# A change to a kernel

A Trainium2 kernel in Tile. Each change is traced through the code before it is run; then its result is given, and at the end why.

## The inputs

From the reference program:

~~~python
D_MODEL = 1024
BATCH = 1
SEQ = 256
DEPTH = 2
CHUNK = 64
MEM_LEN = 256
HEAD_GROUP = 64
A_WIDTH = 384
B_WIDTH = 320
C_WIDTH = 320
MIX_WIDTH = A_WIDTH + B_WIDTH + C_WIDTH
N_MIX_GROUPS = MIX_WIDTH // HEAD_GROUP
C_GROUPS = C_WIDTH // HEAD_GROUP
A_KERNEL = 31
B_KERNEL = 3
GMLP_BLOCK = 128
PROJ_WIDTH = 2 * A_WIDTH + 3 * B_WIDTH + 2 * C_WIDTH
X_HEADS = 4
X_HEAD_DIM = D_MODEL // X_HEADS
D_FF = 2816
N_EXPERTS = 8
TOP_K = 2
D_EXPERT = 3584
N_DENSE = (DEPTH + 1) // 2
N_MOE = DEPTH // 2
EPS = 1e-6
kernel_name = "hybrid_conv_gmlp_moe_encoder"
_drawn_inputs = setup_inputs
def setup_inputs(seed: int = 0) -> dict:
    key = jax.random.key(seed)
    ks = jax.random.split(key, 32)
    f32 = jnp.float32
    def nrm(k, shape, scale):
        return jax.random.normal(k, shape, f32) * scale
    def gain(k, shape):
        return 1.0 + 0.02 * jax.random.normal(k, shape, f32)
    return {
        "x": nrm(ks[0], (BATCH, SEQ, D_MODEL), 1.0),
        "mem": nrm(ks[1], (BATCH, MEM_LEN, D_MODEL), 1.0),
        "norm_mix_g": gain(ks[2], (DEPTH, D_MODEL)),
        "w_in": nrm(ks[3], (DEPTH, D_MODEL, PROJ_WIDTH), D_MODEL ** -0.5),
        "conv_a_w": nrm(ks[4], (DEPTH, A_KERNEL, A_WIDTH), A_KERNEL ** -0.5),
        "conv_a_b": nrm(ks[5], (DEPTH, A_WIDTH), 0.02),
        "ln_a_g": gain(ks[6], (DEPTH, A_WIDTH)),
        "ln_a_b": nrm(ks[7], (DEPTH, A_WIDTH), 0.02),
        "conv_b_w": nrm(ks[8], (DEPTH, B_KERNEL, B_WIDTH), B_KERNEL ** -0.5),
        "ln_c_g": gain(ks[9], (DEPTH, C_WIDTH)),
        "ln_c_b": nrm(ks[10], (DEPTH, C_WIDTH), 0.02),
        "gmlp_ws": nrm(ks[11], (DEPTH, C_GROUPS, GMLP_BLOCK, GMLP_BLOCK), GMLP_BLOCK ** -0.5),
        "gmlp_b": 1.0 + nrm(ks[12], (DEPTH, C_GROUPS, GMLP_BLOCK), 0.1),
        "mix_out_g": gain(ks[13], (DEPTH, MIX_WIDTH)),
        "w_mix_out": nrm(ks[14], (DEPTH, MIX_WIDTH, D_MODEL), MIX_WIDTH ** -0.5),
        "norm_x_g": gain(ks[15], (DEPTH, D_MODEL)),
        "norm_mem_g": gain(ks[16], (DEPTH, D_MODEL)),
        "w_xq": nrm(ks[17], (DEPTH, D_MODEL, D_MODEL), D_MODEL ** -0.5),
        "w_xkv": nrm(ks[18], (DEPTH, D_MODEL, 2 * D_MODEL), D_MODEL ** -0.5),
        "w_xo": nrm(ks[19], (DEPTH, D_MODEL, D_MODEL), D_MODEL ** -0.5),
        "norm_ffn_g": gain(ks[20], (DEPTH, D_MODEL)),
        "ffn_w_gate": nrm(ks[21], (N_DENSE, D_MODEL, D_FF), D_MODEL ** -0.5),
        "ffn_w_up": nrm(ks[22], (N_DENSE, D_MODEL, D_FF), D_MODEL ** -0.5),
        "ffn_w_down": nrm(ks[23], (N_DENSE, D_FF, D_MODEL), D_FF ** -0.5),
        "moe_router": nrm(ks[24], (N_MOE, D_MODEL, N_EXPERTS), D_MODEL ** -0.5),
        "moe_w_gate": nrm(ks[25], (N_MOE, N_EXPERTS, D_MODEL, D_EXPERT), D_MODEL ** -0.5),
        "moe_w_up": nrm(ks[26], (N_MOE, N_EXPERTS, D_MODEL, D_EXPERT), D_MODEL ** -0.5),
        "moe_w_down": nrm(ks[27], (N_MOE, N_EXPERTS, D_EXPERT, D_MODEL), D_EXPERT ** -0.5),
        "norm_final_g": gain(ks[28], (D_MODEL,)),
    }
def setup_inputs(seed=0):
    import zlib
    import numpy as np
    out = dict(_drawn_inputs(seed))
    spreads = {}
    factors = {'ln_c_g': 3.771,
     'ln_c_b': 3.247,
     'norm_x_g': 8.0,
     'norm_mem_g': 3.846,
     'norm_final_g': 7.483,
     'norm_ffn_g': 3.169}
    for name, (base, spread) in spreads.items():
        noise = np.random.default_rng([zlib.crc32(name.encode()), seed]).standard_normal(out[name].shape)
        drawn = base * np.exp(spread * noise) if base else spread * noise
        out[name] = __import__('jax').numpy.asarray(drawn.astype(out[name].dtype))
    for name, factor in factors.items():
        out[name] = (out[name] * factor).astype(out[name].dtype)
    return out
~~~

## The kernel

This version passes the check below. Parts that the changes do not touch are left out, as marked.

~~~python
import contextlib
import numpy as np
import concourse.bass as bass
from concourse import mybir
F32 = mybir.dt.float32
F32R = mybir.dt.float32r
BF16 = mybir.dt.bfloat16
I32 = mybir.dt.int32
AF = mybir.ActivationFunctionType
OP = mybir.AluOpType
AX = mybir.AxisListType
P = 128
D = 1024
S = 256
NT = S // P
KC = D // P
AW, BW, CW = 384, 320, 320
AK, BK = 31, 3
HEADS = 4
FF = 2816
NE = 8
FE = 3584
EPS = 1e-6
RSQRT_SEED = 1597463007.0
C_MIX, C_X, C_MEM, C_FFN, C_OUT = 0, 8, 16, 24, 32
C_AW, C_AB, C_BW, C_GB = 40, 133, 136, 145
NCC = 150
KORD = [6, 7, 4, 5, 3, 0, 1, 2]
ORDER = ["6 b s k a k 6 k m g 9 k r k k t x 8 k 8 k v1000 v",
         "6 b s k a k 6 k m g 9 k r k k t 8 k v1000 v"]
TAPS = [(3, 3, 2), (3, 3, 2)]
SPL = [(j * 512, min(512, FF - j * 512)) for j in range((FF + 511) // 512)]
R_BUFS = 18
M_BUFS = 5
SPLIT_BUFS = 5
SPLIT_AHEAD = 3
SMALL_BUFS = 24
def trunk(tc, x, mem, wa, wb, wc, wl0, wk1, wl1, wff, wmoe, cc, tk, moec, ident_d, gfin, out):
    nc = tc.nc
    PE, ACT, DVE = nc.tensor, nc.scalar, nc.vector
    with contextlib.ExitStack() as c:
        c.enter_context(tc.manual_schedule())
        cp = c.enter_context(tc.tile_pool(name="cp", bufs=1))
        rp = c.enter_context(tc.tile_pool(name="rp", bufs=R_BUFS))
        mp = c.enter_context(tc.tile_pool(name="mp", bufs=M_BUFS))
        hp = c.enter_context(tc.tile_pool(name="hp", bufs=SPLIT_BUFS))
        sp = c.enter_context(tc.tile_pool(name="sp", bufs=SMALL_BUFS))
        pp = c.enter_context(tc.tile_pool(name="pp", bufs=8, space=bass.MemoryType.PSUM))
        n_ = [0]
        def nm(s):
            n_[0] += 1
            return f"{s}{n_[0]}"
        def R(shape, dt=F32, s="r"):
            return rp.tile(shape, dt, name=nm(s), tag="r")
        def M(shape, dt=F32, s="m"):
            return mp.tile(shape, dt, name=nm(s), tag="m")
        def T(shape, dt=F32):
            return sp.tile(shape, dt, name=nm("t"), tag="t")
        def mm(s="mm"):
            return pp.tile([P, 512], F32, name=nm(s), tag="mm")
        h = [cp.tile([P, D], F32, name=f"h{t}") for t in range(NT)]
        ident = cp.tile([P, P], F32, name="ident")
        cct = cp.tile([P, 2 * NCC], F32, name="cct")
        warm = sp.tile([P, 1], F32, name="warm", tag="t")
        nc.gpsimd.memset(warm, 0.0)
        def table(f):
            ACT.activation(warm, warm, f)
        table(AF.Sigmoid)
        nc.sync.dma_start(out=h[0], in_=x[0:P, :])
        nc.sync.dma_start(out=ident, in_=ident_d)
        nc.sync.dma_start(out=cct, in_=cc)
        nc.sync.dma_start(out=h[1], in_=x[P:S, :])
        def col(l, i, n=1):
            return cct[:, l * NCC + i:l * NCC + i + n]
        bg = []
        def pop(n):
            while n and bg:
                q = bg.pop(0)
                q.pop(0)()
                if q:
                    bg.append(q)
                n -= 1
        class Stream:
            def __init__(self, srcs, ahead):
                self.src = srcs
                self.parts = [(i, j, w, f) for i, (_, n, w, f) in enumerate(srcs) for j in range(n)]
                self.ahead = ahead
                self.raw, self.split, self.nd, self.ns, self.i = {}, {}, 0, 0, 0
            def dma(self, upto):
                while self.nd < min(upto, len(self.src)):
                    a, n, w, _ = self.src[self.nd]
                    r = R([P, n * w], s="w")
                    if self.nd:
                        nc.sync.dma_start(out=r, in_=a)
                    else:
                        for j in range(n):
                            nc.sync.dma_start(out=r[:, j * w:(j + 1) * w], in_=a[:, j * w:(j + 1) * w])
                    self.raw[self.nd] = r
                    self.nd += 1
            def do_split(self):
                c, j, w, full = self.parts[self.ns]
                self.dma(c + 1)
                r = self.raw[c][:, j * w:(j + 1) * w]
                if full:
                    self.split[self.ns] = r
                    self.ns += 1
                    self.dma(c + self.ahead)
                    return
                hi = hp.tile([P, w], F32R, name=nm("hi"), tag="hi")
                lo = hp.tile([P, w], F32R, name=nm("lo"), tag="lo")
                ACT.activation(hi, r, AF.Copy)
                DVE.tensor_tensor(lo, r, hi.bitcast(F32), op=OP.subtract)
                self.split[self.ns] = (hi, lo)
                self.ns += 1
                self.dma(c + self.ahead)
            def get(self, held=0):
                i = self.i
                while self.ns < min(i + 1 + SPLIT_AHEAD, i - held + SPLIT_BUFS, len(self.parts)):
                    self.do_split()
                self.i += 1
                return self.split.pop(i)
            def many(self, n):
                return [self.get(held=j) for j in range(n)]
        def mm3(ps, ah, al, bh, bl, start, stop):
            PE.matmul(ps, ah, bh, start=start, stop=False)
            PE.matmul(ps, ah, bl, start=False, stop=False)
            PE.matmul(ps, al, bh, start=False, stop=stop)
        def tok(t):
            return slice(t * P, (t + 1) * P)
        def rsqrt(v, n):
# ... lines 131 to 146 left out
        class Rms:
            def __init__(self, src):
                self.src = src
                self.ss = T([P, NT, 2])
            def sq(self, t, n):
                src = self.src[t][:, n * 512:(n + 1) * 512]
                ACT.activation(M([P, 512], BF16, s="jk"), src, AF.Square, accum_out=self.ss[:, t, n:n + 1])
            def r(self):
                v = T([P, NT])
                DVE.tensor_tensor(v, self.ss[:, :, 0], self.ss[:, :, 1], op=OP.add)
                DVE.tensor_scalar(v, v, 1.0 / D, EPS, op0=OP.mult, op1=OP.add)
                return rsqrt(v, NT)
            def all(self):
                for t in range(NT):
                    for n in range(2):
                        self.sq(t, n)
                return self.r()
        def evict_hl(hi, lo, ps):
            ACT.activation(hi, ps, AF.Copy)
            DVE.tensor_tensor(lo, ps, hi.bitcast(F32), op=OP.subtract)
        def evict_bank(items):
            for hi, lo, ps, g in items:
                ACT.activation(hi, ps, AF.Copy, scale=g)
            for hi, lo, ps, g in items:
                DVE.scalar_tensor_tensor(lo, ps, g, hi.bitcast(F32), op0=OP.mult, op1=OP.subtract)
        class XT:
            def __init__(self, s="xt"):
                self.t = [R([P, 2, 4, S], F32R, s=s) for _ in range(2)]
            def hi(self, k, sl=slice(None)):
                return self.t[k // 4][:, 0, k % 4, sl]
            def lo(self, k, sl=slice(None)):
                return self.t[k // 4][:, 1, k % 4, sl]
        def transpose_in(xt, xs, l, gcol, ks):
            for k0 in range(0, len(ks), 2):
                kk = ks[k0:k0 + 2]
                ps = mm().rearrange("p (k s) -> p k s", k=2)
                for j, k in enumerate(kk):
                    for t in range(NT):
                        PE.transpose(ps[:, j, tok(t)], xs[:, t, k * P:(k + 1) * P], ident)
                evict_bank([(xt.hi(k), xt.lo(k), ps[:, j, :], col(l, gcol + k)) for j, k in enumerate(kk)])
        class Norm:
            def __init__(self, l, gcol, split=True):
                self.l, self.g, self.split = l, gcol, split
                self.xt = XT() if split else None
                self.xf = None if split else R([P, KC, S], s="xf")
                self.rms = Rms(h)
            def T(self, t, k0s=(0, 4)):
                for k0 in k0s:
                    ps = mm()
                    for j in range(4):
                        k = k0 + j
                        PE.transpose(ps[:, j * P:(j + 1) * P], h[t][:, k * P:(k + 1) * P], ident)
                    src = [(k0 + j, ps[:, j * P:(j + 1) * P], col(self.l, self.g + k0 + j)) for j in range(4)]
                    if self.split:
                        evict_bank([(self.xt.hi(k, tok(t)), self.xt.lo(k, tok(t)), p_, g) for k, p_, g in src])
                    else:
                        for k, p_, g in src:
                            if k0:
                                ev = lambda k=k, p_=p_, g=g: DVE.tensor_scalar(
                                    self.xf[:, k, tok(t)], p_, g, None, op0=OP.mult)
                                if t:
                                    bg.append([ev])
                                else:
                                    ev()
                            else:
                                ACT.activation(self.xf[:, k, tok(t)], p_, AF.Copy, scale=g)
            def stats(self):
                self.rms.sq(1, 1)
                self.r = self.rms.r()
        def proj_cm(st, xt, ps):
            wh, wl = st.get()
            for k in range(KC):
                w = slice(k * P, (k + 1) * P)
                mm3(ps, wh[:, w], wl[:, w], xt.hi(k), xt.lo(k), k == 0, k == KC - 1)
        def residual(accs, t, n):
            w = slice(n * 512, (n + 1) * 512)
            DVE.tensor_tensor(h[t][:, w], accs[t][n], h[t][:, w], op=OP.add)
        def out_parts(parts, ks, accs, src, first, last, nxt):
            for t in range(NT):
                for n in range(2):
# ... lines 227 to 237 left out
        def banks():
            return [[mm("acc") for _ in range(2)] for _ in range(NT)]
        def project_out(st, order, src, nxt, hook):
            accs = banks()
            for i, k in enumerate(order[:-3]):
                hook(i)
                out_parts([st.get()], [k], accs, src, i == 0, False, None)
            hook(KC - 3)
            out_parts(st.many(3), order[-3:], accs, src, False, True, nxt)
        class KV:
            def __init__(self, l):
                self.l = l
                self.k = [None, None]
                self.v = [None, None]
                self.nk = 0
                self.nv = 0
            def load(self):
                self.m = R([P, NT, D], s="mem")
                nc.sync.dma_start(out=self.m, in_=mem.rearrange("(t p) d -> p t d", p=P))
            def rows(self):
                return [self.m[:, t, :] for t in range(NT)]
            def stats(self):
                self.r = Rms(self.rows()).all()
            def scale(self):
                for t, m in enumerate(self.rows()):
                    ACT.activation(m, m, AF.Copy, scale=self.r[:, t:t + 1])
# ... lines 264 to 289 left out
            def split_m(self, halves=(0, 1)):
                if halves[0] == 0:
                    self.ms = XT("ms")
                for i in halves:
                    t = self.ms.t[i]
                    src = self.mt[:, 4 * i:4 * i + 4, :]
                    ACT.activation(t[:, 0], src, AF.Copy)
                    DVE.tensor_tensor(t[:, 1], src, t[:, 0].bitcast(F32), op=OP.subtract)
            def v_head(self, st, mid=None):
                hd = self.nv
                self.nv += 1
# ... lines 301 to 314 left out
            def kh(self, hd, d, i):
                return self.k[hd // 2][:, i, hd % 2, d, :]
            def vh(self, hd, m, d, i):
                return self.v[hd // 2][:, i, hd % 2, m, d * P:(d + 1) * P]
# ... lines 319 to 333 left out
        def mixer(l, st, kv, norm, start):
# ... lines 335 to 339 left out
            def load_tk():
                nc.sync.dma_start(out=tkt, in_=tk[l])
                nc.gpsimd.memset(wst[64:128, :, 0:64], 0.0)
# ... lines 343 to 351 left out
            def rr(t):
                return norm.r[:, t:t + 1]
            def tap(dst, src, k, n, wc, bc=None):
                w = col(l, wc + k)[0:n]
                if k:
                    return lambda: DVE.scalar_tensor_tensor(dst, src[:, k:k + S], w, dst, op0=OP.mult, op1=OP.add)
                if bc is None:
                    return lambda: ACT.activation(dst, src[:, 0:S], AF.Copy, scale=w)
                return lambda: ACT.activation(dst, src[:, 0:S], AF.Identity, scale=w, bias=col(l, bc)[0:n])
# ... lines 361 to 369 left out
                def channels():
                    ps = mm()
                    for t in range(NT):
                        PE.transpose(ps[:, tok(t)], g[:, t, :], ident)
                    ACT.activation(ga[:, i, pa:], ps[:, 0:S], AF.Copy)
                    bg.append([tap(ca[:, i, :], ga[:, i, :], k, P, C_AW + i * AK, C_AB + i) for k in range(AK)])
# ... lines 376 to 397 left out
            def b_channels():
                for i, n in enumerate((P, P, 64)):
                    ps = mm()
                    for t in range(NT):
                        PE.transpose(ps[0:n, tok(t)], pr[t][:, i * P:i * P + n], ident)
                    ACT.activation(gb[0:n, i, pb:], ps[0:n, 0:S], AF.Copy)
                    bg.insert(0, [tap(cb[0:n, i, :], gb[0:n, i, :], k, n, C_BW + i * BK) for k in range(BK)])
# ... lines 405 to 411 left out
            table(AF.Silu)
            def ln(dst, src, g, b, on_dve):
                def stats():
                    mv = T([P, NT, 2])
# ... lines 416 to 430 left out
                def affine(t):
                    DVE.tensor_tensor(dst[t], dst[t], g, op=OP.mult)
                    DVE.tensor_tensor(dst[t], dst[t], b, op=OP.add)
                return stats, affine
            def group_rms(c0, n, on_act):
# ... lines 436 to 438 left out
                def squares(g0=0, g1=ng):
                    for t in range(NT):
# ... lines 441 to 447 left out
                        else:
                            ACT.activation(q, y[:, t, c0:c0 + n], AF.Square)
                def scale():
                    if not on_act:
                        for t in range(NT):
# ... lines 453 to 464 left out
            def b_back():
                for t in range(NT):
                    ps = mm()
                    for i, n in enumerate((P, P, 64)):
                        PE.transpose(ps[:, i * P:i * P + n], cb[0:n, i, tok(t)], ident[0:n, 0:n])
                    b = y[:, t, AW:AW + BW]
                    DVE.tensor_tensor(b, ps[:, 0:BW], b, op=OP.mult)
                sq_bc(0, 5)
# ... lines 473 to 484 left out
            def c_gate():
                for t in range(NT):
                    u = y[:, t, AW + BW:]
                    DVE.tensor_tensor(u, cm[t], u, op=OP.mult)
                sq_bc(5, 10)
            yt = XT()
            st_c, af_c = ln(cv, cv, lncg, lncb, 0)
            def affine_c():
                for t in range(NT):
                    af_c(t)
# ... lines 495 to 521 left out
            def hook(i):
                if i == 1:
                    sc_a()
                if i == 4:
                    transpose_in(yt, y, l, C_OUT, KORD[5:8])
            project_out(st, KORD, lambda k, t: (yt.hi(k, tok(t)), yt.lo(k, tok(t))), nxt, hook)
            return nxt
        def attention(l, st, kv, norm, nxt):
            kv.v_head(st, lambda: norm.T(1))
            table(AF.Exp)
# ... lines 532 to 536 left out
            def qproj(hd):
                ps = mm().rearrange("p (d s) -> p d s", d=2)
                for d in range(2):
                    proj_cm(st, xt, ps[:, d, :])
                q[hd] = [M([P, 2, S], F32R, s="q") for _ in range(2)]
                evict_hl(q[hd][0], q[hd][1], ps)
# ... lines 543 to 563 left out
            def p_transpose(hd):
                ps = mm().rearrange("p (m s) -> p m s", m=2)
                e = p.pop(hd)
                for m in range(NT):
                    for t in range(NT):
                        PE.transpose(ps[:, m, tok(t)], e[:, t, m * P:(m + 1) * P], ident)
                pt[hd] = [M([P, NT, S], F32R, s="pt") for _ in range(2)]
                evict_hl(pt[hd][0], pt[hd][1], ps)
            def values(hd):
                ps = mm().rearrange("p (d s) -> p d s", d=2)
                ph, pl = pt.pop(hd)
                for d in range(2):
# ... lines 576 to 582 left out
            def osrc(k, t):
                hd, d = k // 2, k % 2
                return tuple(o[hd // 2][:, i, hd % 2, d, tok(t)] for i in range(2))
            qproj(0)
            qproj(1)
# ... lines 588 to 597 left out
            def hook(i):
                if i == 2:
                    p_transpose(2)
                    p_transpose(3)
                if i == 3:
                    values(2)
                if i == 4:
                    values(3)
            project_out(st, list(range(KC)), osrc, nxt, hook)
        later = []
        def pe_later(n=1):
            for _ in range(n):
                if later:
                    later.pop(0)()
        class Step:
            ahead = before = mid = r = nxt = half = done = None
        def up(st, s, accs, mid=None):
            np_ = s.w // 128
            per = 1024 // s.w
            def part(i, wh, wl, t):
                for j in range(per):
                    k = i * per + j
                    w = slice(j * s.w, (j + 1) * s.w)
                    a, b = s.x(k, t)
                    mm3(accs[t][:, 0:s.w], a, b, wh[:, w], wl[:, w], k == 0, k == KC - 1)
            if mid and s.nt > 1:
                parts = st.many(np_)
                for t in range(s.nt):
                    for i in range(np_):
                        part(i, *parts[i], t)
                        if t == 0 and i == np_ // 2 - 1:
                            mid()
            else:
                for i in range(np_):
                    w = st.get()
                    for t in range(s.nt):
                        part(i, *w, t)
                    if mid and i == 1:
                        mid()
        def act_T(s):
            s.ah, s.al = [], []
            if s.nt > 1:
                both = R([P, NT, 2, 512], F32R, s="ah")
            for t in range(s.nt):
                ps = mm()
                for f in range(s.w // P):
                    PE.transpose(ps[:, f * P:(f + 1) * P], s.a[t][:, f * P:(f + 1) * P], ident)
                if s.nt > 1:
                    ah, al = both[:, t, 0], both[:, t, 1]
                else:
                    ah, al = M([P, 512], F32R, s="ah"), M([P, 512], F32R, s="al")
                evict_hl(ah[:, 0:s.w], al[:, 0:s.w], ps[:, 0:s.w])
                s.ah.append(ah)
                s.al.append(al)
        def down(st, s, hook=None):
            nf = s.w // P
            if s.first:
                s.box["acc"] = [[mm("acc") for _ in range(2)] for _ in range(s.nt)]
            accs = s.box["acc"]
            def src(f, t):
                fs = slice(f * P, (f + 1) * P)
                return s.ah[t][:, fs], s.al[t][:, fs]
            if s.nxt:
                out_parts(st.many(nf), list(range(nf)), accs, src, False, True, s.nxt)
                return
            def part(f, t, n, wh, wl):
                w = slice(n * 512, (n + 1) * 512)
                mm3(accs[t][n], *src(f, t), wh[:, w], wl[:, w], s.first and f == 0, s.last and f == nf - 1)
            for f in range(nf):
                w = st.get()
                for t in range(s.nt):
                    for n in range(2):
                        part(f, t, n, *w)
                        if s.half and f == nf - 1:
                            s.half(n, accs[t][n])
                if f == nf // 2 - 1 and hook:
                    hook()
            if s.done:
                s.done()
        def swiglu(st, steps):
            prev = None
            for s in steps:
                if s.before:
                    s.before()
                if s.ahead:
                    st.ahead = s.ahead
                g = [mm() for _ in range(s.nt)]
                up(st, s, g, s.mid)
                s.a = []
                for t in range(s.nt):
                    a = M([P, 512], s="a")
                    ACT.activation(a[:, 0:s.w], g[t][:, 0:s.w], AF.Silu, scale=s.r(t) if s.r else 1.0)
                    s.a.append(a)
                pe_later()
                if prev:
                    act_T(prev)
                pe_later()
                u = [mm() for _ in range(s.nt)]
                up(st, s, u)
                for t in range(s.nt):
                    a, b = s.a[t][:, 0:s.w], u[t][:, 0:s.w]
                    if s.r:
                        DVE.scalar_tensor_tensor(a, b, s.r(t), a, op0=OP.mult, op1=OP.mult)
                    else:
                        DVE.tensor_tensor(a, b, a, op=OP.mult)
                pe_later()
                if prev:
                    down(st, prev, None if s is not steps[-1] else lambda: act_T(s))
                pe_later()
                prev = s
            down(st, prev)
            pe_later(1000)
        def dense_ffn(st, norm, nxt, before):
            box = {}
            steps = []
            def first_mid():
                norm.T(1)
                table(AF.Silu)
                norm.stats()
            for i, (c0, w) in enumerate(SPL):
# ... lines 718 to 722 left out
                if i == 0:
                    s.mid = first_mid
                s.before = before.get(i)
                if s.last:
                    s.nxt = nxt
                steps.append(s)
            swiglu(st, steps)
        mct = cp.tile([P, 256], F32, name="mct")
        iota = mct[:, 128:256]
        tri = cp.tile([P, 2, P], BF16, name="tri")
        def load_moe():
            f = M([P, P], s="tri")
            nc.sync.dma_start(out=mct, in_=moec[:, 0:256])
            nc.sync.dma_start(out=f, in_=moec[:, 256:384])
            nc.gpsimd.tensor_copy(tri[:, 0, :], f)
            nc.gpsimd.memset(tri[:, 1, :], 1.0)
        def route(norm):
            rt = mct[:, 0:64].rearrange("p (k e) -> p k e", e=NE)
            earlier = mct[:, 64:128].rearrange("p (e f) -> p e f", f=NE)
            ps = mm()
            lp = ps[:, 0:NT * NE].rearrange("p (t e) -> p t e", t=NT)
            def logits(t, ks):
                for k in ks:
                    PE.matmul(lp[:, t, :], norm.xf[:, k, tok(t)], rt[:, k, :], start=k == 0, stop=k == KC - 1)
            norm.rms.sq(1, 1)
            norm.T(1, (0,))
# ... lines 749 to 751 left out
            pop(1000)
            logits(0, range(4, KC))
            logits(1, range(KC))
            lg, rank = T([P, NT, NE]), T([P, NT, NE])
            DVE.tensor_copy(lg, lp)
            a, b = M([P, NT, NE, NE], s="rk"), M([P, NT, NE, NE], s="rk")
            other = lg.unsqueeze(2).to_broadcast([P, NT, NE, NE])
            mine = lg.unsqueeze(3).to_broadcast([P, NT, NE, NE])
            DVE.tensor_tensor(a, other, mine, op=OP.is_gt)
            DVE.tensor_tensor(b, other, mine, op=OP.is_equal)
            DVE.tensor_tensor(b, b, earlier.unsqueeze(1).to_broadcast([P, NT, NE, NE]), op=OP.mult)
            DVE.tensor_tensor(a, a, b, op=OP.add)
            DVE.tensor_reduce(rank, a, axis=AX.X, op=OP.add)
            one, two, sel = T([P, NT, NE]), T([P, NT, NE]), T([P, NT, NE])
            selb = T([P, NT, NE], BF16)
            DVE.tensor_scalar(selb, rank, 1.5, None, op0=OP.is_lt)
            DVE.tensor_scalar(sel, rank, 1.5, None, op0=OP.is_lt)
            pc = mm()
            pos = pc[:, 0:NT * NE].rearrange("p (t e) -> p t e", t=NT)
            cnt = pc[:, 32:32 + NE]
            PE.matmul(pos[:, 0, :], tri[:, 0, :], selb[:, 0, :], start=True, stop=True)
            PE.matmul(pos[:, 1, :], tri[:, 1, :], selb[:, 0, :], start=True, stop=False)
            PE.matmul(pos[:, 1, :], tri[:, 0, :], selb[:, 1, :], start=False, stop=True)
            PE.matmul(cnt, tri[:, 1, :], selb[:, 0, :], start=True, stop=False)
            PE.matmul(cnt, tri[:, 1, :], selb[:, 1, :], start=False, stop=True)
            slot = cp.tile([P, NT, NE], F32, name="slot")
            DVE.scalar_tensor_tensor(slot, pos, 1.0, sel, op0=OP.add, op1=OP.mult)
            comb = cp.tile([P, NT, NE], F32, name="comb")
            nmax = cp.tile([P, 1], I32, name="nmax")
            def weights():
                mxc = T([P, 1])
                DVE.tensor_reduce(mxc, cnt, axis=AX.X, op=OP.max)
                DVE.tensor_copy(nmax, mxc)
                DVE.tensor_scalar(one, rank, 0.5, None, op0=OP.is_lt)
                for t in range(NT):
                    DVE.tensor_scalar(lg[:, t, :], lg[:, t, :], r[:, t:t + 1], None, op0=OP.mult)
                DVE.tensor_tensor(two, sel, one, op=OP.subtract)
                m1, m2 = T([P, NT]), T([P, NT])
                a, b = T([P, NT, NE]), T([P, NT, NE])
                DVE.tensor_tensor(a, one, lg, op=OP.mult)
                DVE.tensor_tensor(b, two, lg, op=OP.mult)
                DVE.tensor_reduce(m1, a, axis=AX.X, op=OP.add)
                DVE.tensor_reduce(m2, b, axis=AX.X, op=OP.add)
                dm, ex, w1, w2 = T([P, NT]), T([P, NT]), T([P, NT]), T([P, NT])
                DVE.tensor_tensor(dm, m2, m1, op=OP.subtract)
                ACT.activation(ex, dm, AF.Exp)
                DVE.tensor_scalar(w1, ex, 1.0, None, op0=OP.add)
                DVE.reciprocal(w1, w1)
                DVE.tensor_tensor(w2, w1, ex, op=OP.mult)
                for t in range(NT):
                    DVE.tensor_scalar(one[:, t, :], one[:, t, :], w1[:, t:t + 1], None, op0=OP.mult)
                    DVE.scalar_tensor_tensor(comb[:, t, :], two[:, t, :], w2[:, t:t + 1], one[:, t, :],
                                             op0=OP.mult, op1=OP.add)
            return (slot, comb, nmax, r, []), weights
        class Final:
            def load(self):
                self.x, self.g = R([P, NT, D], s="fin"), R([P, D], s="gf")
                nc.sync.dma_start(out=self.g, in_=gfin)
                self.rms = Rms(h)
            def half(self, t, n):
                w = slice(n * 512, (n + 1) * 512)
                self.rms.sq(t, n)
                nc.gpsimd.tensor_tensor(self.x[:, t, w], h[t][:, w], self.g[:, w], op=OP.mult)
            def write(self):
                r = self.rms.r()
                for n in range(2):
                    w = slice(n * 512, (n + 1) * 512)
                    DVE.tensor_scalar(self.x[:, 0, w], self.x[:, 0, w], r[:, 0:1], None, op0=OP.mult)
                    ACT.activation(self.x[:, 1, w], self.x[:, 1, w], AF.Copy, scale=r[:, 1:2])
                    for t in range(NT):
                        nc.sync.dma_start(out=out[t * P:(t + 1) * P, w], in_=self.x[:, t, w])
        def moe_pass(l, st, routed, base, presplit=0, mid=None):
            slot, comb, nmax, r, saved = routed
            if base:
                here = T([P, NT, NE])
                DVE.tensor_scalar(here, slot, -float(base), None, op0=OP.add)
                slot = here
            xg, scat = {}, {}
            fin = Final()
            def save():
                xh, xl = R([P, NT, D], F32R, s="xh"), R([P, NT, D], F32R, s="xl")
                for t in range(NT):
                    ACT.activation(xh[:, t, :], h[t], AF.Copy, scale=r[:, t:t + 1])
                    DVE.scalar_tensor_tensor(xl[:, t, :], h[t], r[:, t:t + 1], xh[:, t, :].bitcast(F32),
                                             op0=OP.mult, op1=OP.subtract)
                saved.extend([xh, xl])
            def one_hots(dst, e, *scale):
                ops = dict(op0=OP.is_equal, op1=OP.mult) if scale else dict(op0=OP.is_equal)
                for t in range(NT):
                    DVE.tensor_scalar(dst(t), iota, slot[:, t, e:e + 1], scale[0][:, t:t + 1] if scale else None, **ops)
            def evict_x(e, k, ps):
                return xg[e][:, 0, k], xg[e][:, 1, k], ps, col(l, C_FFN + k)
            def gather_one(e):
                pg = M([P, 2, NT, P], s="pg")
                one_hots(lambda t: pg[:, 0, t, :], e, r)
                one_hots(lambda t: pg[:, 1, t, :], e)
                xg[e] = R([P, 2, KC, P], F32R, s="xg")
                def block(k0):
                    ps = mm()
                    for j in range(4):
                        for t in range(NT):
                            PE.matmul(ps[:, j * P:(j + 1) * P], h[t][:, (k0 + j) * P:(k0 + j + 1) * P],
                                      pg[:, 0, t, :], start=t == 0, stop=t == NT - 1)
                    evict_bank([evict_x(e, k0 + j, ps[:, j * P:(j + 1) * P]) for j in range(4)])
                def back():
                    ps = mm()
                    for t in range(NT):
                        PE.transpose(ps[:, tok(t)], pg[:, 1, t, :], ident)
                    s = M([P, S], F32R, s="sc")
                    ACT.activation(s, ps[:, 0:S], AF.Copy)
                    scat[e] = s
                return [lambda: block(0), lambda: block(4), back]
            def gather_two(e):
                pg = M([P, NT, 2, P], F32R, s="pg")
                for j in range(2):
                    one_hots(lambda t: pg[:, t, j, :], e + j)
                    xg[e + j] = R([P, 2, KC, P], F32R, s="xg")
                def block(k0):
                    ps = mm()
                    for j in range(2):
                        kk = slice((k0 + j) * P, (k0 + j + 1) * P)
                        for t in range(NT):
                            for i, x in enumerate(saved):
                                PE.matmul(ps[:, j * S:(j + 1) * S], x[:, t, kk], pg[:, t].rearrange("p a b -> p (a b)"),
                                          start=t + i == 0, stop=t + i == NT)
                    evict_bank([evict_x(e + i, k0 + j, ps[:, j * S + i * P:j * S + (i + 1) * P])
                                for j in range(2) for i in range(2)])
                def back():
                    ps = mm()
                    for j in range(2):
                        for t in range(NT):
                            PE.transpose(ps[:, j * S + t * P:j * S + (t + 1) * P], pg[:, t, j, :].bitcast(F32), ident)
                    s = M([P, 2, S], F32R, s="sc")
                    ACT.activation(s.rearrange("p a b -> p (a b)"), ps, AF.Copy)
                    for j in range(2):
                        scat[e + j] = s[:, j, :]
                return [lambda k0=k0: block(k0) for k0 in range(0, KC, 2)] + [back]
            def gather(e):
                if not saved:
                    return gather_one(e)
                return [] if e % 2 else gather_two(e)
            def finish(e):
                y = []
                def half(n, acc):
                    if not n:
                        y.append(R([P, 2, D], F32R, s="y"))
                    w = slice(n * 512, (n + 1) * 512)
                    evict_hl(y[0][:, 0, w], y[0][:, 1, w], acc)
                def part(t, n):
                    ps = mm()
                    w = slice(n * 512, (n + 1) * 512)
                    sc = scat[e][:, tok(t)]
                    PE.matmul(ps, sc, y[0][:, 0, w], start=True, stop=False)
                    PE.matmul(ps, sc, y[0][:, 1, w], start=False, stop=True)
                    DVE.scalar_tensor_tensor(h[t][:, w], ps, comb[:, t, e:e + 1], h[t][:, w],
                                             op0=OP.mult, op1=OP.add)
                    if e == NE - 1:
                        fin.half(t, n)
                def done():
                    if e < NE - 1:
                        later.append(lambda: None)
                    for n in range(2):
                        for t in range(NT):
                            later.append(lambda t=t, n=n: part(t, n))
                    if e == NE - 1:
                        later.append(fin.write)
                return half, done
            first = gather(0)
            for _ in range(presplit):
                st.do_split()
            later.append(first.pop())
            for f in first:
                f()
            steps = []
            nj = FE // 512
            for e in range(NE):
                box = {}
                for j in range(nj):
                    s = Step()
                    s.w, s.nt, s.box = 512, 1, box
                    s.x = lambda k, t, e=e: (xg[e][:, 0, k], xg[e][:, 1, k])
                    s.first, s.last = j == 0, j == nj - 1
                    if s.last:
                        s.half, s.done = finish(e)
                    if s.last and e == NE - 1:
                        s.before = fin.load
                    if j == nj - 1 and e + 1 < NE:
                        s.before = lambda e=e + 1: later.extend(gather(e))
                    if e == 0 and j == 0:
                        s.mid = mid
                    if (e, j) == (1, 0) and not base:
                        s.before = save
                    s.ahead = {(0,5):R_BUFS-2,(0,6):R_BUFS-4,(1,5):R_BUFS-5}.get((e, j))
                    steps.append(s)
            swiglu(st, steps)
        def seq(a, n, w, full=False):
            return [(a[i], n, w, full) for i in range(a.shape[0])]
        def group(l):
            return seq(wa[l], 2, 1024) + seq(wb[l], 2, 3 * BW) + seq(wc[l], 2, 2 * CW)
        def rest(a):
            n = a.shape[0] - 16
            return seq(a[0:n], 2, 1024, True) + seq(a[n:], 2, 1024)
        st = Stream(group(0) + rest(wl0) + seq(wff, 2, 1024) + seq(wk1[0:1], 1, 1024, True) + group(1)
                    + seq(wk1[1:2], 1, 1024, True) + rest(wl1) + seq(wmoe, 2, 1024), 3)
        st.dma(3)
        kv = KV(0)
        kv.load()
        norm = Norm(0, C_MIX)
        def start0():
            norm.T(0)
            st.do_split()
            norm.T(1)
            st.do_split()
            norm.r = norm.rms.all()
        norm = mixer(0, st, kv, norm, start0)
        nxt = Norm(0, C_FFN)
        attention(0, st, kv, norm, nxt)
        st.ahead = 6
        kv1 = KV(1)
        norm, nxt = nxt, Norm(1, C_MIX)
        dense_ffn(st, norm, nxt, {1: kv1.load, 2: kv1.stats, 3: kv1.scale, 4: kv1.prep, 5: kv1.split_m})
        st.ahead = 3
        load_moe()
        norm = nxt
        def start1():
            kv1.k_block(st)
            table(AF.Sigmoid)
            norm.T(1)
            norm.stats()
        norm = mixer(1, st, kv1, norm, start1)
        nxt = Norm(1, C_FFN, split=False)
        attention(1, st, kv1, norm, nxt)
        st.ahead = R_BUFS - 1
        routed, weights = route(nxt)
        moe_pass(1, st, routed, 0, 3, weights)
        nv = nc.values_load(routed[2][0:1, 0:1], min_val=0, max_val=S)
        with tc.If(nv > P):
            moe_pass(1, Stream(seq(wmoe, 2, 1024), 5), routed, P)
def _halves(blocks):
    a = np.stack(blocks)
    n = a.shape[0]
    return np.ascontiguousarray(a.reshape(n // 2, 2, P, 1024).transpose(0, 2, 1, 3).reshape(n // 2, P, 2048))
def _cm(w, cols):
    return w[:, cols].reshape(KC, P, P).transpose(1, 0, 2).reshape(P, 1024)
def _groups(a):
    w = a["w_in"]
# ... lines 998 to 1002 left out
    for c0, n in ((2 * AW, 3 * BW), (2 * AW + 3 * BW, 2 * CW)):
        v = w[:, :, c0:c0 + n]
        out.append(np.ascontiguousarray(
            v.reshape(2, KC // 2, 2, P, n).transpose(0, 1, 3, 2, 4).reshape(2, KC // 2, P, 2 * n)))
    return out
def _dense(l, a):
    def r(o, n):
        return list(range(o, o + n))
    wkv = a["w_xkv"][l]
    kb = [_cm(wkv, r(i * P, P)) for i in range(KC)]
    vb = []
    for hd in range(HEADS):
# ... lines 1015 to 1017 left out
    mo = [wm[k * P:(k + 1) * P] for k in KORD]
    q = [_cm(a["w_xq"][l], r(i * P, P)) for i in range(KC)]
    xo = [a["w_xo"][l][k * P:(k + 1) * P] for k in range(KC)]
    rest = vb[0:6] + mo + vb[6:8] + q + xo
    if l == 0:
        return _halves(kb + rest)
    return np.stack(kb[0:2]), _halves(kb[2:8] + rest)
def _ffn_blocks(wg, wu, wd, spl):
    def up(w, c0, n):
        per = 1024 // n
        b = w[:, c0:c0 + n].reshape(KC // per, per, P, n)
        return [b[i].transpose(1, 0, 2).reshape(P, 1024) for i in range(KC // per)]
    def dn(c0, n):
        return [wd[c0 + f * P:c0 + (f + 1) * P] for f in range(n // P)]
    return [(up(wg, c0, n), up(wu, c0, n), dn(c0, n)) for c0, n in spl]
def _pipeline(steps):
    blocks = []
    prev = None
    for g, u, d in steps:
        blocks += g + u
        if prev is not None:
            blocks += prev
        prev = d
    return blocks + prev
# ... lines 1042 to 1084 left out
_INS = ["x", "mem", "wa", "wb", "wc", "wl0", "wk1", "wl1", "wff", "wmoe", "cc", "tk", "moec", "ident", "gfin"]
_OUTS = [((S, D), "float32")]
def kernel(**inputs):
# ... lines 1088 to 1093 left out
    for name in _INS:
        a = np.ascontiguousarray(laid[name])
        arrays[f"in_{name}_dram"] = a
        args.append(nc.dram_tensor(f"in_{name}_dram", a.shape, mybir.dt.from_np(a.dtype), kind="ExternalInput").ap())
    for i, (shape, dtype) in enumerate(_OUTS):
        dt = mybir.dt.from_np(np.dtype(dtype))
        args.append(nc.dram_tensor(f"out_{i}_dram", shape, dt, kind="ExternalOutput").ap())
# ... lines 1101 to 1105 left out
~~~

## The check

Each version is built for the chip and then run in the instruction-level simulator with its race detector on. The run must end, and the outputs must be finite and agree with the reference within bounds. A version can fail by a data race, a semaphore race, a deadlock, NaN or inf, wrong values, a read of memory that it has not written, or a refusal by the build. The simulator fills memory that was never written with NaN and refuses most reads of bytes that still belong to an earlier tile. Tile gives a tile its slot at its first write; tiles of one tag take their slots in the order in which the code first writes them, while other ready work may be reordered; a deadlock over slots is found when the kernel is built.

## Change 1, to the kernel above

~~~diff
--- before.py
+++ after.py
@@ -37,7 +37,7 @@
 SMALL_BUFS = 24
 def trunk(tc, x, mem, wa, wb, wc, wl0, wk1, wl1, wff, wmoe, cc, tk, moec, ident_d, gfin, out):
     nc = tc.nc
-    PE, ACT, DVE = nc.tensor, nc.scalar, nc.vector
+    PE, ACT, DVE, POOL = nc.tensor, nc.scalar, nc.vector, nc.gpsimd
     with contextlib.ExitStack() as c:
         c.enter_context(tc.manual_schedule())
         cp = c.enter_context(tc.tile_pool(name="cp", bufs=1))
@@ -620,7 +620,7 @@
                     w = slice(j * s.w, (j + 1) * s.w)
                     a, b = s.x(k, t)
                     mm3(accs[t][:, 0:s.w], a, b, wh[:, w], wl[:, w], k == 0, k == KC - 1)
-            if mid and s.nt > 1:
+            if mid:
                 parts = st.many(np_)
                 for t in range(s.nt):
                     for i in range(np_):
@@ -632,8 +632,6 @@
                     w = st.get()
                     for t in range(s.nt):
                         part(i, *w, t)
-                    if mid and i == 1:
-                        mid()
         def act_T(s):
             s.ah, s.al = [], []
             if s.nt > 1:
@@ -778,23 +776,22 @@
             DVE.scalar_tensor_tensor(slot, pos, 1.0, sel, op0=OP.add, op1=OP.mult)
             comb = cp.tile([P, NT, NE], F32, name="comb")
             nmax = cp.tile([P, 1], I32, name="nmax")
+            a, dm, ex, w1, w2 = T([P, NT, NE]), T([P, NT, 1]), T([P, NT]), T([P, NT]), T([P, NT])
             def weights():
+                POOL.tensor_scalar(one, rank, 0.5, None, op0=OP.is_lt)
+                POOL.tensor_tensor(two, sel, one, op=OP.subtract)
+                POOL.tensor_tensor(a, two, one, op=OP.subtract)
+                POOL.tensor_tensor(a, a, lg, op=OP.mult)
+                for w in (4, 2):
+                    POOL.tensor_tensor(a[:, :, 0:w], a[:, :, 0:w], a[:, :, w:2 * w], op=OP.add)
+                POOL.tensor_tensor(dm, a[:, :, 0:1], a[:, :, 1:2], op=OP.add)
+                for t in range(NT):
+                    ACT.activation(ex[:, t:t + 1], dm[:, t, :], AF.Exp, scale=r[:, t:t + 1])
+                table(AF.Silu)
+            def combine():
                 mxc = T([P, 1])
                 DVE.tensor_reduce(mxc, cnt, axis=AX.X, op=OP.max)
                 DVE.tensor_copy(nmax, mxc)
-                DVE.tensor_scalar(one, rank, 0.5, None, op0=OP.is_lt)
-                for t in range(NT):
-                    DVE.tensor_scalar(lg[:, t, :], lg[:, t, :], r[:, t:t + 1], None, op0=OP.mult)
-                DVE.tensor_tensor(two, sel, one, op=OP.subtract)
-                m1, m2 = T([P, NT]), T([P, NT])
-                a, b = T([P, NT, NE]), T([P, NT, NE])
-                DVE.tensor_tensor(a, one, lg, op=OP.mult)
-                DVE.tensor_tensor(b, two, lg, op=OP.mult)
-                DVE.tensor_reduce(m1, a, axis=AX.X, op=OP.add)
-                DVE.tensor_reduce(m2, b, axis=AX.X, op=OP.add)
-                dm, ex, w1, w2 = T([P, NT]), T([P, NT]), T([P, NT]), T([P, NT])
-                DVE.tensor_tensor(dm, m2, m1, op=OP.subtract)
-                ACT.activation(ex, dm, AF.Exp)
                 DVE.tensor_scalar(w1, ex, 1.0, None, op0=OP.add)
                 DVE.reciprocal(w1, w1)
                 DVE.tensor_tensor(w2, w1, ex, op=OP.mult)
@@ -802,7 +799,7 @@
                     DVE.tensor_scalar(one[:, t, :], one[:, t, :], w1[:, t:t + 1], None, op0=OP.mult)
                     DVE.scalar_tensor_tensor(comb[:, t, :], two[:, t, :], w2[:, t:t + 1], one[:, t, :],
                                              op0=OP.mult, op1=OP.add)
-            return (slot, comb, nmax, r, []), weights
+            return (slot, comb, nmax, r, []), weights, combine
         class Final:
             def load(self):
                 self.x, self.g = R([P, NT, D], s="fin"), R([P, D], s="gf")
@@ -820,7 +817,7 @@
                     ACT.activation(self.x[:, 1, w], self.x[:, 1, w], AF.Copy, scale=r[:, 1:2])
                     for t in range(NT):
                         nc.sync.dma_start(out=out[t * P:(t + 1) * P, w], in_=self.x[:, t, w])
-        def moe_pass(l, st, routed, base, presplit=0, mid=None):
+        def moe_pass(l, st, routed, base, presplit=0, early=None, most=None):
             slot, comb, nmax, r, saved = routed
             if base:
                 here = T([P, NT, NE])
@@ -829,67 +826,37 @@
             xg, scat = {}, {}
             fin = Final()
             def save():
-                xh, xl = R([P, NT, D], F32R, s="xh"), R([P, NT, D], F32R, s="xl")
-                for t in range(NT):
-                    ACT.activation(xh[:, t, :], h[t], AF.Copy, scale=r[:, t:t + 1])
-                    DVE.scalar_tensor_tensor(xl[:, t, :], h[t], r[:, t:t + 1], xh[:, t, :].bitcast(F32),
-                                             op0=OP.mult, op1=OP.subtract)
-                saved.extend([xh, xl])
-            def one_hots(dst, e, *scale):
-                ops = dict(op0=OP.is_equal, op1=OP.mult) if scale else dict(op0=OP.is_equal)
-                for t in range(NT):
-                    DVE.tensor_scalar(dst(t), iota, slot[:, t, e:e + 1], scale[0][:, t:t + 1] if scale else None, **ops)
-            def evict_x(e, k, ps):
-                return xg[e][:, 0, k], xg[e][:, 1, k], ps, col(l, C_FFN + k)
-            def gather_one(e):
-                pg = M([P, 2, NT, P], s="pg")
-                one_hots(lambda t: pg[:, 0, t, :], e, r)
-                one_hots(lambda t: pg[:, 1, t, :], e)
-                xg[e] = R([P, 2, KC, P], F32R, s="xg")
+                saved.append(R([P, NT, D], s="hs"))
+                for t in range(NT):
+                    ACT.activation(saved[0][:, t, :], h[t], AF.Copy)
+            def gather(e):
+                box = {}
+                def one_hot():
+                    pg = M([P, 2, NT, P], s="pg")
+                    for t in range(NT):
+                        DVE.tensor_scalar(pg[:, 0, t, :], iota, slot[:, t, e:e + 1], r[:, t:t + 1],
+                                          op0=OP.is_equal, op1=OP.mult)
+                    for t in range(NT):
+                        DVE.tensor_scalar(pg[:, 1, t, :], iota, slot[:, t, e:e + 1], None, op0=OP.is_equal)
+                    box["pg"] = pg
+                    xg[e] = R([P, 2, KC, P], F32R, s="xg")
                 def block(k0):
                     ps = mm()
                     for j in range(4):
+                        kk = slice((k0 + j) * P, (k0 + j + 1) * P)
                         for t in range(NT):
-                            PE.matmul(ps[:, j * P:(j + 1) * P], h[t][:, (k0 + j) * P:(k0 + j + 1) * P],
-                                      pg[:, 0, t, :], start=t == 0, stop=t == NT - 1)
-                    evict_bank([evict_x(e, k0 + j, ps[:, j * P:(j + 1) * P]) for j in range(4)])
+                            src = saved[0][:, t, kk] if saved else h[t][:, kk]
+                            PE.matmul(ps[:, j * P:(j + 1) * P], src, box["pg"][:, 0, t, :],
+                                      start=t == 0, stop=t == NT - 1)
+                    evict_bank([(xg[e][:, 0, k0 + j], xg[e][:, 1, k0 + j], ps[:, j * P:(j + 1) * P],
+                                 col(l, C_FFN + k0 + j)) for j in range(4)])
                 def back():
                     ps = mm()
                     for t in range(NT):
-                        PE.transpose(ps[:, tok(t)], pg[:, 1, t, :], ident)
-                    s = M([P, S], F32R, s="sc")
-                    ACT.activation(s, ps[:, 0:S], AF.Copy)
-                    scat[e] = s
-                return [lambda: block(0), lambda: block(4), back]
-            def gather_two(e):
-                pg = M([P, NT, 2, P], F32R, s="pg")
-                for j in range(2):
-                    one_hots(lambda t: pg[:, t, j, :], e + j)
-                    xg[e + j] = R([P, 2, KC, P], F32R, s="xg")
-                def block(k0):
-                    ps = mm()
-                    for j in range(2):
-                        kk = slice((k0 + j) * P, (k0 + j + 1) * P)
-                        for t in range(NT):
-                            for i, x in enumerate(saved):
-                                PE.matmul(ps[:, j * S:(j + 1) * S], x[:, t, kk], pg[:, t].rearrange("p a b -> p (a b)"),
-                                          start=t + i == 0, stop=t + i == NT)
-                    evict_bank([evict_x(e + i, k0 + j, ps[:, j * S + i * P:j * S + (i + 1) * P])
-                                for j in range(2) for i in range(2)])
-                def back():
-                    ps = mm()
-                    for j in range(2):
-                        for t in range(NT):
-                            PE.transpose(ps[:, j * S + t * P:j * S + (t + 1) * P], pg[:, t, j, :].bitcast(F32), ident)
-                    s = M([P, 2, S], F32R, s="sc")
-                    ACT.activation(s.rearrange("p a b -> p (a b)"), ps, AF.Copy)
-                    for j in range(2):
-                        scat[e + j] = s[:, j, :]
-                return [lambda k0=k0: block(k0) for k0 in range(0, KC, 2)] + [back]
-            def gather(e):
-                if not saved:
-                    return gather_one(e)
-                return [] if e % 2 else gather_two(e)
+                        PE.transpose(ps[:, tok(t)], box["pg"][:, 1, t, :], ident)
+                    scat[e] = M([P, S], F32R, s="sc")
+                    ACT.activation(scat[e], ps[:, 0:S], AF.Copy)
+                return [one_hot, lambda: block(0), lambda: block(4), back]
             def finish(e):
                 y = []
                 def half(n, acc):
@@ -916,12 +883,21 @@
                     if e == NE - 1:
                         later.append(fin.write)
                 return half, done
+            def prepare(e):
+                first, *rest = gather(e)
+                first()
+                later.extend(rest)
             first = gather(0)
-            for _ in range(presplit):
-                st.do_split()
             later.append(first.pop())
-            for f in first:
+            if most:
+                later.append(most)
+            for i, f in enumerate(first):
                 f()
+                if i == 0:
+                    for _ in range(presplit):
+                        st.do_split()
+                    if early:
+                        early()
             steps = []
             nj = FE // 512
             for e in range(NE):
@@ -936,12 +912,10 @@
                     if s.last and e == NE - 1:
                         s.before = fin.load
                     if j == nj - 1 and e + 1 < NE:
-                        s.before = lambda e=e + 1: later.extend(gather(e))
-                    if e == 0 and j == 0:
-                        s.mid = mid
+                        s.before = lambda e=e + 1: prepare(e)
                     if (e, j) == (1, 0) and not base:
                         s.before = save
-                    s.ahead = {(0,5):R_BUFS-2,(0,6):R_BUFS-4,(1,5):R_BUFS-5}.get((e, j))
+                    s.ahead = {(0,5):R_BUFS-2,(0,6):R_BUFS-4}.get((e, j))
                     steps.append(s)
             swiglu(st, steps)
         def seq(a, n, w, full=False):
@@ -982,8 +956,8 @@
         nxt = Norm(1, C_FFN, split=False)
         attention(1, st, kv1, norm, nxt)
         st.ahead = R_BUFS - 1
-        routed, weights = route(nxt)
-        moe_pass(1, st, routed, 0, 3, weights)
+        routed, weights, combine = route(nxt)
+        moe_pass(1, st, routed, 0, 3, weights, combine)
         nv = nc.values_load(routed[2][0:1, 0:1], min_val=0, max_val=S)
         with tc.If(nv > P):
             moe_pass(1, Stream(seq(wmoe, 2, 1024), 5), routed, P)
~~~

### Trace

1. The hunks, in order.
- Adds the name `POOL` for `nc.gpsimd`.
- `up`: the `st.many` branch now runs on `mid` alone; the `i == 1` call of `mid()` is removed.
- `route`: `a, dm, ex, w1, w2` (tag "t") are declared outside; `weights` moves to GpSimd plus two `Exp` and `table(AF.Silu)`; a new `combine` keeps the VectorE half, including `DVE.tensor_reduce(mxc, cnt, ...)` on the PSUM tile `pc` (tag "mm").
- `route` returns three values; `moe_pass` takes `early, most`.
- `save` keeps one fp32 copy "hs" (tag "r"); a single `gather` replaces both old ones (tags "m", "r", "mm").
- `prepare` runs `one_hot` at once; `most` is queued in `later` behind `back`; presplit and `early` follow `one_hot`.
- `s.mid` is no longer set for experts; the `(1,5)` entry of `ahead` is dropped.
- The call passes `weights, combine`.

2. `up`. Only `dense_ffn` still sets `s.mid`, on step 0. Its `s.nt` is set in left-out lines; for `nt > 1` old and new conditions agree. Expert steps have `mid = None` and take the else branch.

3. Are the GpSimd operands legal? The Trainium skill (PSUM — Partial Sum Buffer) bars GpSimd from PSUM. `rank`, `sel`, `lg`, `one`, `two`, `a`, `dm` are all `T(...)` tiles in SBUF; `lg` was filled by `DVE.tensor_copy(lg, lp)`. All are fp32 on partitions 0 to 127. Each partition reads only itself, so no Q7 core reads another core's output. Whether `is_lt` is accepted in a GpSimd `tensor_scalar`, the Trainium skill does not say; this stays open as a build risk.

4. Arithmetic. `two = sel - one`, then `a = (two - one) * lg`: minus the top logit, plus the second. With `w = 4`, columns 0:4 += 4:8; with `w = 2`, 0:2 += 2:4; `dm = a[0] + a[1]`. The written range equals the first input and is disjoint from the second. `dm` is l2 − l1 unscaled; `scale=r[:, t:t + 1]` gives exp(r·(l2 − l1)), as before. Since l2 ≤ l1, `ex` ≤ 1 and is finite. `r` comes from left-out lines 749 to 751.

5. Writers before readers. `a` is first written by `POOL.tensor_tensor(a, two, one, ...)`, `dm` and `ex` within `weights`, `w1, w2` in `combine`. `combine` is issued later than `early()`. Its `comb` is first read in `part`, after step (0,6); `nmax` after the pass. The inner `a` closes over the newly bound tile, as the rebinding precedes the `def`. Both orders hold.

6. How long does `pc` now live? Its last reader is `DVE.tensor_reduce(mxc, cnt, ...)`. Tag "mm" has 8 slots. First writes after `pc` (number 1), in code order:
- `block(0)`: 2; `block(4)`: 3.
- step (0,0): `g`: 4. First `pe_later` runs `back`: 5. No `prev`. Second `pe_later` runs `most`, which reads `cnt`.
At most 5 tiles are involved before the release, under 8. The old code read `cnt` inside the first `up`, at number 4. No slot cycle on PSUM, and the VectorE read of `pc` shares its bank with no later matmul.

7. Gathers for experts 0 and 1 read `h`. `prepare(1)` runs at (0,6), queueing `block(0), block(4), back`, which the first three `pe_later` calls of (0,6) consume. `done(0)` fires in `down(prev)` during (1,0), queueing a no-op and four `part` calls. `save` is the `before` of (1,0), so it is traced before any `part` writes `h`. Experts 2 to 7 are gathered at (e−1,6) from `saved[0]`, the untouched `h`, scaled by `r` in `pg[:, 0]`. The second pass has `saved` filled. fp32 stationary and fp32 moving operands match the old `gather_one`; each 128-column group in a bank closes (`t == 0`, `t == 1`) before the next `start`, so a cleared written-bit hits no open group.

8. Tag "m", 5 slots. Steady step j holds `a(j-1)`, `a(j)`, `ah`, `al` of j−1 and `scat`. At (e,6): `scat[e]` is still alive until the parts in (e+1,1); `pg` is written first, then `a6`, then `act_T` writes `ah, al`. Before `act_T`: `scat[e]`, `a5`, `pg`, `a6` = 4. The previous `ah, al` were released by the `down` in (e,5). `ah` takes slot 5. `al` needs one more; `a5` is released by the transposes already issued in `act_T`, so `al` gets it. Then `back` needs `scat[e+1]`: live are `scat[e]`, `pg`, `a6`, `ah`, `al` = 5. `pg` is released by `back`'s own transposes, which precede the ScalarE write of `scat[e+1]`. It closes.
At (e+1,0): `scat[e]`, `scat[e+1]`, `a6`, new `a0`; `ah5, al5` released by the `down` in (e,6). `ah6` takes slot 5, `al6` takes that of `a6`. At (e+1,1): the no-op ran at the end of (e+1,0); `a1` joins two `scat`, `a0`: 4; `ah0` 5; `al0` takes `a0`'s slot. Closed. The earlier write of `pg`, at `before`, waits only on TensorE work already issued.

9. Tag "r", 18 slots, 8 KiB each; "hs" is 2·1024·4 = 8192 bytes per partition, equal to a raw chunk. With `ahead = A`, `do_split` on chunk c issues up to chunk c+A−1, so A raws are live; chunks below c are already split and free.
- Up to (0,4): A = 17, plus `xg0` = 18. `norm.xf` was released by the logits.
- (0,5): A = 16. (0,6): A = 14; `xg1` is first written in `block(0)`. Each step uses 12 parts = 6 chunks, so the front has fallen back by then: `xg0`, `xg1`, 14 raws = 16.
- (1,0): `save` writes "hs": `xg0` is released after the `up` of (0,6); `xg1`, hs, 14 raws, then `y0` = 17.
- (e,6), e ≥ 1: hs, `xg[e]`, `xg[e+1]`, 14 raws = 17; `y[e-1]` was released in (e,1). At (e+1,0): hs, `xg[e+1]`, `y[e]`, 14 = 17.
- (7,6): `fin.x`, `fin.g`, hs, `xg7`, `y7` = 5, with the stream near its end and no more chunks to issue.
Dropping `(1,5)` is covered, since `save` now holds one tile, not two, and gathers no longer come in pairs.

10. Presplit moved after `one_hot`. `st.do_split()` three times takes 3 of 5 "hi"/"lo" slots. Its DMAs fill the "r" slots to at most 17 raws; `xg0` needs the 18th at `evict_bank`. The old code issued presplit before `xg0`'s first write as well, and the count is 17 + 1 = 18, provided attention tiles free, which depends only on earlier work.

11. Tag "t", 24 slots: five tiles now take slots at first write as before; `m1, m2, b` are gone, so pressure falls. `table(AF.Silu)` rewrites `warm`, written by the initial `memset`; Silu of a finite value stays finite.

12. Weighing. No step leads to a certain fault: values match, slots on "m", "r" and "mm" close by count. The riskiest new access is `combine` reading `cnt` late from `pc`, closed by `later.append(most)` directly behind `back`, five tiles into eight slots. Residual risks are a build refusal of the GpSimd compare and a slot cycle in the full "m" or "r" pool. The forecast is a pass.

Verdict before the run: it passes the check (chance of passing: 70 in 100).

### Result

The version passed the check.

## Why change 1 passed

A near version deadlocked:

~~~text
DeadlockException: Deadlock detected!
Tile y1279_7274 (needed by I-7275, InstActivation from kernel.py::165) is waiting for a slot of tag 'r' of pool 'rp' (bufs=18); all of that tag's slots are held by w1184_6861, w1189_6883, w1194_6906, w1199_6928, w1211_6977, w1223_7045, w1228_7067, w1235_7095, w1240_7117, w1248_7146, w1253_7168, w1263_7202, w1268_7224, w1273_7247, w1278_7269, xg1201_6941, xh1241_7125, xl1242_7126.
If the tiles on a line above must be live at the same time, raise bufs= for their tag or give some of them another tag.
  line 1101, in kernel: with _tile.TileContext(nc) as tc:
~~~

From that version to this one (the hunks that bear on the fault; 9 others are left out):

~~~diff
--- before.py
+++ after.py
@@ -830,65 +827,35 @@
             fin = Final()
             def save():
-                xh, xl = R([P, NT, D], F32R, s="xh"), R([P, NT, D], F32R, s="xl")
-                for t in range(NT):
-                    ACT.activation(xh[:, t, :], h[t], AF.Copy, scale=r[:, t:t + 1])
-                    DVE.scalar_tensor_tensor(xl[:, t, :], h[t], r[:, t:t + 1], xh[:, t, :].bitcast(F32),
-                                             op0=OP.mult, op1=OP.subtract)
-                saved.extend([xh, xl])
-            def one_hots(dst, e, *scale):
-                ops = dict(op0=OP.is_equal, op1=OP.mult) if scale else dict(op0=OP.is_equal)
-                for t in range(NT):
-                    DVE.tensor_scalar(dst(t), iota, slot[:, t, e:e + 1], scale[0][:, t:t + 1] if scale else None, **ops)
-            def evict_x(e, k, ps):
-                return xg[e][:, 0, k], xg[e][:, 1, k], ps, col(l, C_FFN + k)
-            def gather_one(e):
-                pg = M([P, 2, NT, P], s="pg")
-                one_hots(lambda t: pg[:, 0, t, :], e, r)
-                one_hots(lambda t: pg[:, 1, t, :], e)
-                xg[e] = R([P, 2, KC, P], F32R, s="xg")
+                saved.append(R([P, NT, D], s="hs"))
+                for t in range(NT):
+                    ACT.activation(saved[0][:, t, :], h[t], AF.Copy)
+            def gather(e):
+                box = {}
+                def one_hot():
+                    pg = M([P, 2, NT, P], s="pg")
+                    for t in range(NT):
+                        DVE.tensor_scalar(pg[:, 0, t, :], iota, slot[:, t, e:e + 1], r[:, t:t + 1],
+                                          op0=OP.is_equal, op1=OP.mult)
+                    for t in range(NT):
+                        DVE.tensor_scalar(pg[:, 1, t, :], iota, slot[:, t, e:e + 1], None, op0=OP.is_equal)
+                    box["pg"] = pg
+                    xg[e] = R([P, 2, KC, P], F32R, s="xg")
                 def block(k0):
                     ps = mm()
                     for j in range(4):
+                        kk = slice((k0 + j) * P, (k0 + j + 1) * P)
                         for t in range(NT):
-                            PE.matmul(ps[:, j * P:(j + 1) * P], h[t][:, (k0 + j) * P:(k0 + j + 1) * P],
-                                      pg[:, 0, t, :], start=t == 0, stop=t == NT - 1)
-                    evict_bank([evict_x(e, k0 + j, ps[:, j * P:(j + 1) * P]) for j in range(4)])
+                            src = saved[0][:, t, kk] if saved else h[t][:, kk]
+                            PE.matmul(ps[:, j * P:(j + 1) * P], src, box["pg"][:, 0, t, :],
+                                      start=t == 0, stop=t == NT - 1)
+                    evict_bank([(xg[e][:, 0, k0 + j], xg[e][:, 1, k0 + j], ps[:, j * P:(j + 1) * P],
+                                 col(l, C_FFN + k0 + j)) for j in range(4)])
                 def back():
                     ps = mm()
                     for t in range(NT):
-                        PE.transpose(ps[:, tok(t)], pg[:, 1, t, :], ident)
-                    s = M([P, S], F32R, s="sc")
-                    ACT.activation(s, ps[:, 0:S], AF.Copy)
-                    scat[e] = s
-                return [lambda: block(0), lambda: block(4), back]
-            def gather_two(e):
-                pg = M([P, NT, 2, P], F32R, s="pg")
-                for j in range(2):
-                    one_hots(lambda t: pg[:, t, j, :], e + j)
-                    xg[e + j] = R([P, 2, KC, P], F32R, s="xg")
-                def block(k0):
-                    ps = mm()
-                    for j in range(2):
-                        kk = slice((k0 + j) * P, (k0 + j + 1) * P)
-                        for t in range(NT):
-                            for i, x in enumerate(saved):
-                                PE.matmul(ps[:, j * S:(j + 1) * S], x[:, t, kk], pg[:, t].rearrange("p a b -> p (a b)"),
-                                          start=t + i == 0, stop=t + i == NT)
-                    evict_bank([evict_x(e + i, k0 + j, ps[:, j * S + i * P:j * S + (i + 1) * P])
-                                for j in range(2) for i in range(2)])
-                def back():
-                    ps = mm()
-                    for j in range(2):
-                        for t in range(NT):
-                            PE.transpose(ps[:, j * S + t * P:j * S + (t + 1) * P], pg[:, t, j, :].bitcast(F32), ident)
-                    s = M([P, 2, S], F32R, s="sc")
-                    ACT.activation(s.rearrange("p a b -> p (a b)"), ps, AF.Copy)
-                    for j in range(2):
-                        scat[e + j] = s[:, j, :]
-                return [lambda k0=k0: block(k0) for k0 in range(0, KC, 2)] + [back]
-            def gather(e):
-                if not saved:
-                    return gather_one(e)
-                return [] if e % 2 else gather_two(e)
+                        PE.transpose(ps[:, tok(t)], box["pg"][:, 1, t, :], ident)
+                    scat[e] = M([P, S], F32R, s="sc")
+                    ACT.activation(scat[e], ps[:, 0:S], AF.Copy)
+                return [one_hot, lambda: block(0), lambda: block(4), back]
             def finish(e):
                 y = []
@@ -937,10 +913,8 @@
                         s.before = fin.load
                     if j == nj - 1 and e + 1 < NE:
-                        s.before = lambda e=e + 1: later.extend(gather(e))
-                    if e == 0 and j == 0:
-                        s.mid = mid
+                        s.before = lambda e=e + 1: prepare(e)
                     if (e, j) == (1, 0) and not base:
                         s.before = save
-                    s.ahead = {(0,5):R_BUFS-2,(0,6):R_BUFS-3,(1,1):R_BUFS-4,(1,5):R_BUFS-5}.get((e, j))
+                    s.ahead = {(0,5):R_BUFS-2,(0,6):R_BUFS-4}.get((e, j))
                     steps.append(s)
             swiglu(st, steps)
~~~

The near version failed on tag "r" (`bufs=18`) at the first write of expert 0's `y`, in `half` during step (1,0). By the code, `self.dma(c + self.ahead)` keeps up to `ahead` raw chunks in slots, and every other live "r" tile adds to that. By the message, `y` found all 18 slots held and the build stopped with a deadlock.

The near version had `(0,6):R_BUFS-3`, which is 15, and a `save` with two tiles. Its message lists 15 `w` tiles plus `xg1201_6941`, `xh1241_7125` and `xl1242_7126`, which makes 18, so `y1279_7274` needed a 19th slot. Its `(1,1):R_BUFS-4` applies one step too late. The wait is likely a cycle: the oldest chunk is freed only by a split that ScalarE runs behind I-7275. Tile found this while building, so no program was produced.

Here `(0,6):R_BUFS-4` gives 14 chunks, and `saved.append(R([P, NT, D], s="hs"))` keeps one tile. With `xg[1]` and `y` the total is 17. The kernel before the change also had `xh` and `xl`, and was protected by `R_BUFS-4`: 14 + 1 + 2 + 1 = 18. By count, 15 chunks with one saved tile would also fit (not run). Gathering one expert at a time gives 14 + `hs` + two `xg` = 17, so `(1,5)` can go.

The trace in hindsight. Step 9 decided it: 14 chunks, `xg1`, `hs` and `y0` make 17 of 18. It skipped the second pass, where (0,5) counts 16 + `xg0` + `hs` = 18.

Step 8, "The earlier write of `pg`", is false: the old `gather_one` and `gather_two` also wrote `pg` inside `s.before`. Step 10, "Presplit moved after `one_hot`", is false: the old `gather(0)` wrote the one-hots before presplit too. Its "3 of 5" also leaves out the two expert parts that the last `st.many(3)` of attention had already split, so presplit fills all five "hi"/"lo" slots.

Steps 2 (`s.nt`), 4 (`r`) and 10 (attention tiles) rested on left-out lines. The result settles that the build accepts `is_lt` on GpSimd and finds no slot cycle in "m", "r" or "mm". The simulator pass settles nothing about the chip.

To carry over. When a change alters a prefetch depth or the number of long-lived tiles that share a pool tag with the prefetched chunks, count depth plus the other live tiles at each first write, in code order, against `bufs`. Check also that a lowered depth takes effect before the first write that needs the slot.
